# A change to a kernel

A Trainium2 kernel in Tile. Each change is traced through the code before it is run; then its result is given, and at the end why.

## The inputs

From the reference program:

~~~python
D_MODEL = 1024
BATCH = 1
SEQ = 256
DEPTH = 2
BLOCK = 128
A_HEADS = 8
A_HEAD_DIM = 64
A_WIDTH = A_HEADS * A_HEAD_DIM
DILATED = ((128, 1), (512, 4), (2048, 16))
B_WIDTH = D_MODEL - A_WIDTH
SCONV_WIDTH = 3
IN_SPLITS = (A_WIDTH, A_WIDTH, A_WIDTH, B_WIDTH, B_WIDTH, B_WIDTH)
IN_WIDTH = sum(IN_SPLITS)
RET_HEADS = 4
RET_KDIM = D_MODEL // RET_HEADS
RET_VDIM = 2 * D_MODEL // RET_HEADS
RET_CHUNK = 128
ROPE_BASE = 10000.0
D_FF = 2816
FFN_CONV_WIDTH = 3
EPS = 1e-6
N_EVEN = (DEPTH + 1) // 2
N_ODD = DEPTH // 2
CHUNK = 64
N_A = DEPTH // 2
N_B = DEPTH - N_A
POOL_WINDOWS = (2, 4, 8, 16)
N_POOL = len(POOL_WINDOWS)
POOL_GD = D_MODEL // N_POOL
N_HEADS = 8
QK_NOPE = 128
QK_ROPE = 64
V_DIM = 128
Q_RANK = 384
KV_RANK = 256
ROPE_THETA = 10000.0
ATTN_SCALE = 1.0 / math.sqrt(QK_NOPE + QK_ROPE)
Q_BLOCK = 128
N_GROUPS = 4
EXPERTS_PER_GROUP = 8
N_EXPERTS = N_GROUPS * EXPERTS_PER_GROUP
TOP_K = 2
D_EXPERT = 512
ROW_BLOCK = 256
_drawn_inputs = setup_inputs
def setup_inputs(seed=0):
    out = dict(first_inputs(seed))
    for name, value in second_inputs(seed + 1).items():
        if name != "x":
            out[name + "_2"] = value
    return out
def setup_inputs(seed=0):
    import zlib
    import numpy as np
    out = dict(_drawn_inputs(seed))
    spreads = {}
    factors = {'even_q_gain': 4.707,
     'even_k_gain': 4.775,
     'pool_norm_2': 3.025,
     'pool_b_2': 3.457,
     'pool_scale_2': 2.744,
     'kv_in_norm_2': 8.0,
     'kv_norm_2': 8.0,
     'attn_norm_2': 8.0,
     'q_norm_2': 8.0,
     'router_group_b_2': 21.436,
     'router_expert_b_2': 3.86,
     'final_norm_2': 8.104}
    for name, (base, spread) in spreads.items():
        noise = np.random.default_rng([zlib.crc32(name.encode()), seed]).standard_normal(out[name].shape)
        drawn = base * np.exp(spread * noise) if base else spread * noise
        out[name] = __import__('jax').numpy.asarray(drawn.astype(out[name].dtype))
    for name, factor in factors.items():
        out[name] = (out[name] * factor).astype(out[name].dtype)
    return out
~~~

## The kernel

This version passes the check below. Parts that the changes do not touch are left out, as marked.

~~~python
import math
from contextlib import ExitStack
import numpy as np
import concourse.bass as bass
import concourse.tile as tile
from concourse import mybir
from concourse._compat import with_exitstack
F32 = mybir.dt.float32
F32R = mybir.dt.float32r
I32 = mybir.dt.int32
BF16 = mybir.dt.bfloat16
AF = mybir.ActivationFunctionType
OP = mybir.AluOpType
AX = mybir.AxisListType
PSUM = bass.MemoryType.PSUM
P = 128
S = 256
NT = S // P
D = 1024
KT = D // P
EPS = 1e-6
N_FB = 22
N_E = 32
# ... lines 24 to 40 left out
NCOLS = _n
# ... lines 42 to 54 left out
        self.tiles = {}
# ... lines 56 to 91 left out
        V = self.nc.vector
# ... lines 93 to 121 left out
class Net:
    def __init__(self, ctx, tc, io, out, stop=None):
        self.tc, self.nc, self.io, self.out, self.stop = tc, tc.nc, io, out, stop
        self.keep = ctx.enter_context(tc.tile_pool(name="keep", bufs=1))
        self.ringp = ctx.enter_context(tc.tile_pool(name="ringp", bufs=1))
        self.wp = ctx.enter_context(tc.tile_pool(name="wp", bufs=1))
        self.ph = ctx.enter_context(tc.tile_pool(name="ph", bufs=1))
# ... lines 129 to 152 left out
    def w4(self, tag, shape, dt=F32):
        return self.ph.tile(shape, dt, name="w4" + tag, tag="w4" + tag)
    def t2(self, i, shape, dt=F32):
        return self.ph.tile(shape, dt, name=f"t2_{i}", tag=f"t2_{i}")
    def t1(self, i, shape, dt=F32):
        return self.ph.tile(shape, dt, name=f"t1_{i}", tag=f"t1_{i}")
    def small(self, name, shape, dt=F32, bufs=1):
        return self.sm.tile(shape, dt, name=name, tag=name, bufs=bufs)
    def col(self, name, i=0):
        o, _ = COLS[name]
        return self.cols[:, o + i:o + i + 1]
# ... lines 164 to 176 left out
        V = self.nc.vector
# ... lines 178 to 181 left out
        V.tensor_scalar(y, v.bitcast(I32), 1, None, op0=OP.arith_shift_right)
# ... lines 183 to 204 left out
        self.nc.vector.tensor_tensor(xs, ps, xs, op=OP.add)
# ... lines 206 to 241 left out
    def parts(self):
        return (self.ph.tile([P, KT, S], F32R, name="xh", tag="x8a"),
                self.ph.tile([P, KT, S], F32R, name="xl", tag="x8b"))
# ... lines 245 to 363 left out
    def start(self):
        nc, io = self.nc, self.io
        self.x = self.keep.tile([P, NT, D], F32, name="x")
        self.cols = self.keep.tile([P, NCOLS], F32, name="cols")
# ... lines 368 to 374 left out
        nc.sync.dma_start(self.cols, io["cols"])
# ... lines 376 to 387 left out
    def router_consts(self):
        nc, io = self.nc, self.io
        self.rw, self.rbias = [], []
        for l in range(2):
            w = self.keep.tile([P, KT, 36], F32, name=f"rw{l}")
            b = self.keep.tile([P, 36], F32, name=f"rb{l}")
            nc.gpsimd.dma_start(w, io["router_w"][l])
            nc.gpsimd.dma_start(b, io["router_b"][l:l + 1].to_broadcast([P, 36]))
            o, n = COLS[f"moe_r{l}"]
            nc.gpsimd.tensor_tensor(w, w, self.cols[:, o:o + n, None].to_broadcast([P, KT, 36]), op=OP.mult)
            self.rw.append(w)
            self.rbias.append(b)
    def by_512(self, bank, xh, xl, steps=True):
        ps = [bank() for _ in range(NT)]
        for kt in range(KT):
            wh, wl = self.sp.get()
            for tt in range(NT):
                ts = slice(tt * P, (tt + 1) * P)
                self.mm3(ps[tt], xh[:, kt, ts], xl[:, kt, ts], wh, wl, start=kt == 0, stop=kt == KT - 1)
# ... lines 407 to 426 left out
        V, A = self.nc.vector, self.nc.scalar
# ... lines 428 to 449 left out
    def even(self, hl):
        nc, V, A = self.nc, self.nc.vector, self.nc.scalar
# ... lines 452 to 456 left out
        z4 = self.w4("f", [P, 4 * S])
# ... lines 458 to 486 left out
        norm = [self.w4("a", [P, NT, 512]), self.w4("b", [P, NT, 512])]
        qkT = [self.w4("d", [P, 4, S]), self.w4("e", [P, 4, S])]
        def normed(i):
            for tt in range(NT):
                V.tensor_tensor(norm[i][:, tt, :].rearrange("p (h d) -> p h d", d=64),
                                qk[i][tt].rearrange("p (h d) -> p h d", d=64),
                                st["f"][:, tt, i, :, None].to_broadcast([P, 8, 64]), op=OP.mult)
# ... lines 494 to 507 left out
        v = self.w4("c", [P, NT, 512])
# ... lines 509 to 512 left out
        bh = self.w4("h", [P, 4, S], F32R)
        bl = self.w4("g", [P, 4, S], F32R)
        av = {}
        def head(h):
# ... lines 517 to 523 left out
            def values():
                if h == 0:
                    av["h"] = self.w4("a", [P, 4, S], F32R)
                    av["l"] = self.w4("b", [P, 4, S], F32R)
# ... lines 528 to 537 left out
        def conv(i, pc, pg):
            c1, t, y = (self.t1(n, [P, S]) for n in range(3))
# ... lines 540 to 555 left out
        for i in range(4):
            pc, pg = self.pb(), self.pb()
            for kt in range(KT):
                wh, wl = sp.get()
                for b, o in enumerate((pc[:, 0:S], pc[:, S:2 * S], pg[:, 0:S])):
                    c = slice(b * P, (b + 1) * P)
                    self.mm3(o, wh[:, c], wl[:, c], xh[:, kt, :], xl[:, kt, :],
                             start=kt == 0 and b != 1, stop=kt == KT - 1)
# ... lines 564 to 571 left out
    def ffn(self, l, hl, early=None, late=None):
        nc, V, A = self.nc, self.nc.vector, self.nc.scalar
        xh, xl = hl
        sp = self.sp
        us = [self.w4(t, [P, 2, S + 2]) for t in "abc"]
# ... lines 577 to 586 left out
        def act(j, ps):
            u = us[j % 3]
            y = self.t2(j % 2, [P, 2, S])
            s = self.t1(j % 2, [P, S])
            h = self.t2(2 + j % 4, [P, 2, 1, S], F32R)
            hid[j] = (h[:, 0], h[:, 1], 0)
            def scaled():
                V.tensor_tensor(u[:, :, 2:], ps.rearrange("p (a t) -> p a t", a=2),
                                st["rb"][:, None, :].to_broadcast([P, 2, S]), op=OP.mult)
# ... lines 596 to 610 left out
        for j in range(N_FB):
            ps = self.pb()
            for g in range(4):
                wh, wl = sp.get()
                for k in range(2):
                    kt = 2 * g + k
                    for gv in range(2):
                        c = slice((2 * k + gv) * P, (2 * k + gv + 1) * P)
                        self.mm3(ps[:, gv * S:(gv + 1) * S], wh[:, c], wl[:, c], xh[:, kt, :], xl[:, kt, :],
                                 start=kt == 0 and gv == 0, stop=kt == KT - 1)
# ... lines 621 to 643 left out
    def retention_consts(self):
        self.rot = self.w4("f", [P, 4, S])
        self.nc.gpsimd.dma_start(self.rot[:, 0:2, :], self.io["rot"])
        self.decay = self.w4("d", [P, 4, S])
        self.nc.gpsimd.dma_start(self.decay, self.io["decay"])
        self.router_consts()
    def retention(self, hl):
        nc, V, A = self.nc, self.nc.vector, self.nc.scalar
# ... lines 652 to 655 left out
        def got_rb(rb):
            V.tensor_tensor(self.rot[:, 2:4, :], self.rot[:, 0:2, :],
                            rb[:, None, :].to_broadcast([P, 2, S]), op=OP.mult)
# ... lines 659 to 675 left out
        for h in range(4):
            pq, pk = self.pb(), self.pb()
            for kt in range(KT):
                wh, wl = sp.get()
                for b in range(4):
                    c = slice(b * P, (b + 1) * P)
                    o = (pq, pk)[b // 2][:, (b % 2) * S:(b % 2 + 1) * S]
                    self.mm3(o, wh[:, c], wl[:, c], xh[:, kt, :], xl[:, kt, :],
                             start=kt == 0 and b % 2 == 0, stop=kt == KT - 1)
                sp.used()
                self.tick()
            qk = self.w4("a", [P, 2, 2, S])
            def rotated(i, ps):
                t = [self.t2(2 * i + j, [P, 2, S]) for j in range(2)]
                def products():
                    for j in range(2):
                        V.tensor_tensor(t[j], ps.rearrange("p (a t) -> p a t", a=2),
                                        self.rot[:, 2 + j:3 + j, :].to_broadcast([P, 2, S]), op=OP.mult)
# ... lines 694 to 699 left out
            v = self.w4("c", [P, NT, 512])
# ... lines 701 to 714 left out
            sg = self.w4("e", [P, NT, 512])
# ... lines 716 to 724 left out
            o = self.w4("g", [P, NT, 512])
# ... lines 726 to 740 left out
            def first_t(h=h, o=o):
                oT[h] = tuple(self.w4(t, [P, 4, S], F32R) for t in ("hb" if h < 3 else "af"))
# ... lines 743 to 749 left out
    def pool_consts(self):
        nc, io = self.nc, self.io
        self.win = [self.w4("d", [P, 4, PW]), self.w4("e", [P, 4, P])]
        nc.gpsimd.dma_start(self.win[0], io["win"][:, :4 * PW].rearrange("p (g t) -> p g t", g=4))
        nc.gpsimd.dma_start(self.win[1], io["win"][:, 4 * PW:].rearrange("p (g t) -> p g t", g=4))
        self.pb_row = self.w4("f", [1, D])
        self.ps_row = self.w4("g", [P, D])
        nc.gpsimd.dma_start(self.pb_row, io["pool_b"][0:1].rearrange("o g c -> o (g c)"))
        nc.gpsimd.dma_start(self.ps_row, io["pool_scale"].to_broadcast([P, D]))
        nc.gpsimd.tensor_tensor(self.pb_row, self.pb_row, self.ps_row[0:1, :], op=OP.mult)
    def pool_weights(self):
# ... lines 761 to 763 left out
        for half in range(2):
# ... lines 765 to 768 left out
            hi = self.w4("hc"[half], [P, 1024], F32R)
            lo = self.w4("ab"[half], [P, 1024], F32R)
# ... lines 771 to 776 left out
        nc, V = self.nc, self.nc.vector
# ... lines 778 to 811 left out
    def first_max(self, v, n, rev, tag):
        V = self.nc.vector
        m = self.small("fm_m" + tag, [P, NT])
        V.tensor_reduce(m, v, axis=AX.X, op=OP.max)
        hot = self.small("fm_h" + tag, [P, NT, n])
        for tt in range(NT):
            V.scalar_tensor_tensor(hot[:, tt, :], v[:, tt, :], m[:, tt:tt + 1], rev, op0=OP.is_equal, op1=OP.mult)
        k = self.small("fm_k" + tag, [P, NT])
        V.tensor_reduce(k, hot, axis=AX.X, op=OP.max)
        V.tensor_tensor(hot, rev[:, None, :].to_broadcast([P, NT, n]), k[:, :, None].to_broadcast([P, NT, n]),
                        op=OP.is_equal)
        return m, hot
    def route_turn(self):
        self.xT = self.ph.tile([P, KT, S], F32, name="xT", tag="x8a")
# ... lines 826 to 829 left out
                dst = self.xT[:, 2 * b:2 * b + 2, :]
                src = banks[b].rearrange("p (a t) -> p a t", a=2)
                if b % 2:
                    self.nc.vector.tensor_copy(dst, src)
                else:
                    self.nc.scalar.copy(dst, src)
            return lambda: None
        return turn
    def route(self, l):
        nc, V, A = self.nc, self.nc.vector, self.nc.scalar
        ps = self.pa()
        for half in range(2):
            for tt in range(NT):
                for kt in range(4 * half, 4 * half + 4):
                    self.mm(ps[:, tt * 36:(tt + 1) * 36], self.xT[:, kt, tt * P:(tt + 1) * P], self.rw[l][:, kt, :],
                            start=kt == 0 and tt == 0, stop=kt == KT - 1)
        for tt in range(NT):
            self.squares(tt)
        r = self.rstd()
        self.xg = self.ph.tile([P, NT, KT, P], F32, name="xg", tag="x8b")
        for tt in range(NT):
            A.activation(self.xg[:, tt], self.x[:, tt, :].rearrange("t (p k) -> t k p", k=KT), AF.Copy,
                         scale=r[:, tt:tt + 1])
        lg = self.small("lg", [P, NT, 36])
        for tt in range(NT):
            V.scalar_tensor_tensor(lg[:, tt, :], ps[:, tt * 36:(tt + 1) * 36], r[:, tt:tt + 1], self.rbias[l],
                                   op0=OP.mult, op1=OP.add)
        gl = lg[:, :, 0:4]
        m, ghot = self.first_max(gl, 4, self.cst("i4"), "g")
        ex = self.small("ex", [P, NT, 4])
        V.tensor_tensor(ex, gl, m[:, :, None].to_broadcast([P, NT, 4]), op=OP.subtract)
        A.activation(ex, ex, AF.Exp)
        el4 = self.small("el4", [P, NT, 4, 8])
        V.tensor_tensor(el4, lg[:, :, 4:36].rearrange("p t (g e) -> p t g e", g=4),
                        ghot[:, :, :, None].to_broadcast([P, NT, 4, 8]), op=OP.mult)
        el = self.small("el", [P, NT, 8])
        V.tensor_reduce(el, el4.rearrange("p t g e -> p t e g"), axis=AX.X, op=OP.add)
        l1, hot1 = self.first_max(el, 8, self.cst("i8"), "1")
        V.scalar_tensor_tensor(el, hot1, NEG, el, op0=OP.mult, op1=OP.add)
        l2, hot2 = self.first_max(el, 8, self.cst("i8"), "2")
        e2 = self.small("e2", [P, NT])
        V.tensor_tensor(e2, l2, l1, op=OP.subtract)
        A.activation(e2, e2, AF.Exp)
        A.preload_act_table(AF.Silu)
        oh = self.small("oh", [P, 2, NT, 4, 8])
        for c, hot in enumerate((hot1, hot2)):
            V.tensor_tensor(oh[:, c], ghot[:, :, :, None].to_broadcast([P, NT, 4, 8]),
                            hot[:, :, None, :].to_broadcast([P, NT, 4, 8]), op=OP.mult)
        both = self.small("both", [P, NT, 32])
        ohf = oh.rearrange("p c t g e -> p c t (g e)")
        V.tensor_tensor(both, ohf[:, 0], ohf[:, 1], op=OP.add)
        ps, tot = self.pa(), self.pa()
        tri, ones = self.cst("tri"), self.ones
        self.mm(ps[:, 0:64], tri, both.rearrange("p t e -> p (t e)"), stop=False)
        self.mm(ps[:, 32:64], ones, both[:, 0, :], start=False)
        for tt in range(NT):
            self.mm(tot[:, 0:32], ones, both[:, tt, :], start=tt == 0, stop=tt == 1)
        den = self.small("den", [P, NT])
        V.tensor_reduce(den, ex, axis=AX.X, op=OP.add)
        t = self.small("e2p", [P, NT])
        V.tensor_scalar(t, e2, 1.0, None, op0=OP.add)
        V.tensor_tensor(den, den, t, op=OP.mult)
        V.reciprocal(den, den)
        self.gate = self.small("gate", [P, NT, 2])
        V.tensor_copy(self.gate[:, :, 0], den)
        V.tensor_tensor(self.gate[:, :, 1], den, e2, op=OP.mult)
        pos = self.small("pos", [P, NT, 32])
        V.tensor_tensor(pos, ps[:, 0:64].rearrange("p (t e) -> p t e", t=NT),
                        self.cst("ebase")[:, None, :].to_broadcast([P, NT, 32]), op=OP.add)
        V.tensor_tensor(ohf, ohf, pos[:, None, :, :].to_broadcast([P, 2, NT, 32]), op=OP.mult)
        self.place = self.small("place", [P, NT, 2])
        V.tensor_reduce(self.place.rearrange("p t c -> p c t"), ohf, axis=AX.X, op=OP.add)
        return tot
    def counts(self, tot):
        V = self.nc.vector
        self.places = self.small("places", [P, 16, 4])
        V.tensor_tensor(self.places, self.place.rearrange("p t c -> p (t c)")[:, None, :].to_broadcast([P, 16, 4]),
                        self.cst("pbase")[:, :, None].to_broadcast([P, 16, 4]), op=OP.subtract)
        cmax = self.small("cmax", [1, 1])
        V.tensor_reduce(cmax, tot[0:1, 0:32], axis=AX.X, op=OP.max)
# ... lines 910 to 916 stand in the diff
        slot = self.cst("slot")
        for tt in range(NT):
            V.tensor_scalar(t[:, tt, :], slot, place[:, 2 * tt:2 * tt + 1], None, op0=OP.is_equal)
# ... lines 920 to 926 stand in the diff
            for k in range(4):
# ... lines 928 to 937 stand in the diff
        for n in range(4):
            V.tensor_scalar(b[:, n, :], self.cst("slot"), place[:, n:n + 1], g[:, n:n + 1],
# ... lines 940 to 945 stand in the diff
        wT = self.t2(4 + i % 3, [P, S])
        self.nc.scalar.copy(wT, ps[:, :S])
        return wT
    def hidden(self, pg, pu):
        s = self.t2(1, [P, 512])
        self.nc.scalar.activation(s, pg, AF.Silu)
        h = self.t2(2, [P, 4, P])
        self.nc.vector.tensor_tensor(h.rearrange("s k p -> s p k"), s.rearrange("s (p k) -> s p k", k=4),
                                     pu.rearrange("s (p k) -> s p k", k=4), op=OP.mult)
        return h
    def hidden_t(self, h):
        ps = self.pb()
        for k in range(4):
            self.transpose(ps[:, k * P:(k + 1) * P], h[:, k, :])
        hT = self.t2(3, [P, 4, P])
        self.nc.scalar.copy(hT, ps.rearrange("p (k s) -> p k s", k=4))
        return hT
    def overflow(self, l, over, i):
        nc, V = self.nc, self.nc.vector
        rv = nc.values_load(over[0:1, 0:1], min_val=0, max_val=1)
        place = self.small("oplace", [P, 4])
        cur = self.small("ocur", [P, 4])
        with self.tc.If(rv > 0):
            V.tensor_copy(place, self.place.rearrange("p t c -> p (t c)"))
            with self.tc.For_i(0, N_E, 2) as e0:
                def load(w, k, e, i):
                    t = self.w4("gh"[self.ow % 2], [P, 1024])
                    self.ow += 1
                    src = self.io[w][l][bass.ds(e0 + e, 1)].rearrange("o (p k) f -> p (o k f)", k=k)
                    nc.gpsimd.dma_start(t, src[:, i * 1024:(i + 1) * 1024])
                    return t
# ... lines 977 to 984 stand in the diff
                        for b in range(4):
                            for e in range(2):
                                t = load(wn, 8, e, b)
                                for k in range(2):
                                    self.mm(ps[64 * e:64 * e + 64, :], xg[:, 2 * b + k, 64 * e:64 * e + 64],
                                            t[:, k * 512:(k + 1) * 512], start=b + k == 0, stop=b == 3 and k == 1)
                        gu.append(ps)
                    hT = self.hidden_t(self.hidden(*gu))
                    py = [self.pb() for _ in range(2)]
                    for k in range(4):
                        for e in range(2):
                            t = load("e_down", 4, e, k)
                            for c in range(2):
                                self.mm(py[c][64 * e:64 * e + 64, :], hT[:, k, 64 * e:64 * e + 64],
                                        t[:, c * 512:(c + 1) * 512], start=k == 0, stop=k == 3)
                    y = self.w4("f", [P, D])
                    for c in range(2):
                        V.tensor_copy(y[:, c * 512:(c + 1) * 512], py[c])
                    for tt in range(NT):
                        for c in range(2):
                            ps = self.pb()
                            self.mm(ps, wT[:, tt * P:(tt + 1) * P], y[:, c * 512:(c + 1) * 512])
                            xs = self.x[:, tt, c * 512:(c + 1) * 512]
                            V.tensor_tensor(xs, ps, xs, op=OP.add)
                V.tensor_scalar(place, place, -512.0, None, op0=OP.add)
    def moe(self, l):
        nc, V, A, T = self.nc, self.nc.vector, self.nc.scalar, self.nc.tensor
        base = self.moe_first[l]
        n_pair = N_E // 2
        tot = self.route(l)
        acc = [[self.pa() for _ in range(2)] for _ in range(NT)]
        xg, wT, y = {}, {}, {}
# ... lines 1017 to 1033 stand in the diff
                        for e in range(2):
# ... lines 1035 to 1044 stand in the diff
                        part(i - 1, tt, c)
            hT = self.hidden_t(h)
            py = [self.pb() for _ in range(2)]
            for b in range(2):
                n = c0 + 8 + 2 * b
                t = [self.ring.get(n + e, n) for e in range(2)]
                for k in range(2):
                    for c in range(2):
                        for e in range(2):
                            self.mm(py[c][64 * e:64 * e + 64, :], hT[:, 2 * b + k, 64 * e:64 * e + 64],
                                    t[e][:, k * 1024 + c * 512:k * 1024 + (c + 1) * 512],
                                    start=b + k == 0, stop=b + k == 2)
            y[i] = self.w4("cd"[i % 2], [P, D])
            A.copy(y[i][:, 0:512], py[0])
            V.tensor_copy(y[i][:, 512:], py[1])
            if i == OVER_AT:
                self.overflow(l, over, i + 2)
        last = n_pair - 1
        if l == 0:
            self.sp = self.sp2
            self.sp.fill()
            hl, turn = self.split_turn(None)
            def block(half, n):
                for tt in range(NT):
                    part(last, tt, half)
            self.close(acc, 1, block, turn)
            return hl
        fin = self.w4("e", [P, D])
        nc.gpsimd.dma_start(fin, self.io["final_norm"][None, :].to_broadcast([P, D]))
        for tt in range(NT):
            for c in range(2):
                part(last, tt, c)
                self.residual(tt, c, acc[tt][c])
            self.squares(tt)
            r = self.rstd(tt)
            o = self.w4("gh"[tt], [P, D])
            for c in range(2):
                cs = slice(c * 512, (c + 1) * 512)
                V.scalar_tensor_tensor(o[:, cs], self.x[:, tt, cs], r, fin[:, cs], op0=OP.mult, op1=OP.mult)
                nc.sync.dma_start(self.out[0, tt * P:(tt + 1) * P, cs], o[:, cs])
    def rope(self, x1, x2, o1, o2, cos, sin, t):
        V = self.nc.vector
        V.tensor_tensor(t[0], x1, cos, op=OP.mult)
        V.tensor_tensor(t[1], x2, sin, op=OP.mult)
        V.tensor_tensor(t[2], x2, cos, op=OP.mult)
        V.tensor_tensor(t[3], x1, sin, op=OP.mult)
        V.tensor_tensor(o1, t[0], t[1], op=OP.subtract)
        V.tensor_tensor(o2, t[2], t[3], op=OP.add)
    def mla(self, hl):
        nc, V, A = self.nc, self.nc.vector, self.nc.scalar
        sp = self.sp
        ts = [slice(t * P, (t + 1) * P) for t in range(NT)]
        cos = self.cst("cos").rearrange("p (t d) -> p t d", t=NT)
        sin = self.cst("sin").rearrange("p (t d) -> p t d", t=NT)
        A.preload_act_table(AF.Exp)
        xh, xl = hl
        st = {}
        self.chain(*self.norms(st), wait=2)
        def down(n):
            ps = [self.pa() for _ in range(NT)]
            for kt in range(KT):
                wh, wl = sp.get()
                for tt in range(NT):
                    self.mm3(ps[tt][:, :n], xh[:, kt, ts[tt]], xl[:, kt, ts[tt]], wh[:, :n], wl[:, :n],
                             start=kt == 0, stop=kt == KT - 1)
                sp.used()
                self.tick()
            return ps
        def normed(ps, n, tag, outs):
            ss = self.small("ml_s" + tag, [P, NT])
            f = {}
            def squares():
                for tt in range(NT):
                    A.activation(self.junk[:, :n], ps[tt][:, :n], AF.Square, scale=st["r"][:, tt:tt + 1],
                                 accum_out=ss[:, tt:tt + 1])
            def roots():
                V.tensor_scalar(ss, ss, 1.0 / n, EPS, op0=OP.mult, op1=OP.add)
                f["f"] = self.rsqrt(ss, NT, "m" + tag)
                V.tensor_tensor(f["f"], f["f"], st["r"], op=OP.mult)
            def scaled():
# ... lines 1125 to 1145 left out
        cT4 = self.w4("a", [P, 2, 2, S], F32R)
# ... lines 1147 to 1150 left out
        rt = [self.t1(i, [P, NT, 32]) for i in range(4)]
# ... lines 1152 to 1165 left out
        cqT = [self.w4("b", [P, 3, S], F32R), self.w4("c", [P, 3, S], F32R)]
# ... lines 1167 to 1174 left out
        for g in range(2):
            t = self.w4("de"[g], [P, 4, S])
# ... lines 1177 to 1188 left out
        for g in range(2):
            t = self.w4("fg"[g], [P, NT, 512])
# ... lines 1191 to 1208 left out
        qrT = self.w4("a", [P, 4, S])
        def rope_q(tt):
            x = pr[tt].rearrange("p (h j d) -> p h j d", h=8, j=2)
            o = qr[tt].rearrange("p (h j d) -> p h j d", h=8, j=2)
            cb = cos[:, tt:tt + 1, :].to_broadcast([P, 8, 32])
            sb = sin[:, tt:tt + 1, :].to_broadcast([P, 8, 32])
            t = [self.t1(i, [P, 8, 32]) for i in range(4)]
# ... lines 1216 to 1224 left out
        def q_part(g):
            if g == 0:
                st["q"] = self.w4("h", [P, 4, S])
# ... lines 1228 to 1245 left out
        def head(h):
# ... lines 1247 to 1257 left out
            def values():
                if h == 0:
                    st["oh"] = self.ph.tile([P, KT, S], F32R, name="oh", tag="x8a")
                    st["ol"] = self.ph.tile([P, KT, S], F32R, name="ol", tag="x8b")
# ... lines 1262 to 1361 left out
def _layout(inputs):
# ... lines 1363 to 1367 left out
    cols = {
# ... lines 1369 to 1380 left out
    for l in range(2):
        cols[f"ffn_norm{l}"] = by_p(a["ffn_norm"][l][:, None])
        cols[f"conv{l}"] = a["ffn_conv_w"][l].reshape(3, 44, P).transpose(2, 0, 1)
        cols[f"moe_r{l}"] = by_p(a["ffn_norm_2"][l][:, None])
        cols[f"moe_g{l}"] = a["ffn_norm_2"][l].reshape(P, KT)
    packed = np.zeros((P, NCOLS), np.float32)
    for name, (o, w) in COLS.items():
        packed[:, o:o + w] = cols[name].reshape(P, w)
    io["cols"] = packed
# ... lines 1390 to 1392 left out
    chb = w[:, :, 1536:].reshape(P, KT, 3, 4, P)[:, :, [1, 2, 0]]
# ... lines 1394 to 1400 left out
    qk = np.stack([by_p(a["ret_wq"][0]).reshape(P, KT, 4, 256), by_p(a["ret_wk"][0]).reshape(P, KT, 4, 256)], axis=3)
# ... lines 1402 to 1407 left out
    up = a["ffn_w_up"].reshape(2, KT, P, 2, N_FB, P).transpose(0, 4, 2, 1, 3, 5)
# ... lines 1409 to 1442 left out
~~~

## The check

Each version is built for the chip and then run in the instruction-level simulator with its race detector on. The run must end, and the outputs must be finite and agree with the reference within bounds. A version can fail by a data race, a semaphore race, a deadlock, NaN or inf, wrong values, a read of memory that it has not written, or a refusal by the build. The simulator fills memory that was never written with NaN and refuses most reads of bytes that still belong to an earlier tile. Tile gives a tile its slot at its first write; tiles of one tag take their slots in the order in which the code first writes them, while other ready work may be reordered; a deadlock over slots is found when the kernel is built.

## Change 1, to the kernel above

~~~diff
--- before.py
+++ after.py
@@ -910,7 +910,7 @@
         over = self.small("over", [1, 1], I32)
         V.tensor_scalar(over, cmax, float(CAP), None, op0=OP.is_gt)
         return over
-    def gather(self, l, place, i, tag=None):
+    def hot(self, place):
         V = self.nc.vector
         hot = self.t1(1, [P, NT, P])
         t = self.t1(0, [P, NT, P])
@@ -920,7 +920,9 @@
         for tt in range(NT):
             V.scalar_tensor_tensor(hot[:, tt, :], slot, place[:, 2 * tt + 1:2 * tt + 2], t[:, tt, :],
                                    op0=OP.is_equal, op1=OP.add)
-        xg = self.w4(tag or "ab"[i % 2], [P, KT, P])
+        return hot
+    def gather(self, l, hot, tag):
+        xg = self.w4(tag, [P, KT, P])
         o, _ = COLS[f"moe_g{l}"]
         for b in range(2):
             ps = self.pb()
@@ -928,10 +930,11 @@
                 for tt in range(NT):
                     self.mm(ps[:, k * P:(k + 1) * P], self.xg[:, tt, 4 * b + k, :], hot[:, tt, :],
                             start=tt == 0, stop=tt == NT - 1)
-            V.tensor_tensor(xg[:, 4 * b:4 * b + 4, :], ps.rearrange("p (k s) -> p k s", k=4),
-                            self.cols[:, o + 4 * b:o + 4 * b + 4, None].to_broadcast([P, 4, P]), op=OP.mult)
+            self.nc.vector.tensor_tensor(xg[:, 4 * b:4 * b + 4, :], ps.rearrange("p (k s) -> p k s", k=4),
+                                         self.cols[:, o + 4 * b:o + 4 * b + 4, None].to_broadcast([P, 4, P]),
+                                         op=OP.mult)
         return xg
-    def shares(self, place, i):
+    def shares(self, place):
         V = self.nc.vector
         b = self.t2(0, [P, 4, P])
         g = self.gate.rearrange("p t c -> p (t c)")
@@ -940,6 +943,8 @@
                             op0=OP.is_equal, op1=OP.mult)
         w = self.t1(2, [P, NT, P])
         V.tensor_tensor(w, b[:, 0:4:2, :], b[:, 1:4:2, :], op=OP.add)
+        return w
+    def shares_t(self, w, i):
         ps = self.pb()
         for tt in range(NT):
             self.transpose(ps[:, tt * P:(tt + 1) * P], w[:, tt, :])
@@ -977,8 +982,8 @@
                 self.ow = 0
                 for rnd in range(1, S // CAP):
                     V.tensor_scalar(cur, place, float(-CAP * rnd), None, op0=OP.add)
-                    xg = self.gather(l, cur, 0, "e")
-                    wT = self.shares(cur, i)
+                    xg = self.gather(l, self.hot(cur), "e")
+                    wT = self.shares_t(self.shares(cur), i)
                     gu = []
                     for wn in ("e_gate", "e_up"):
                         ps = self.pb()
@@ -1017,17 +1022,22 @@
         def part(i, tt, c):
             self.mm(acc[tt][c], wT[i][:, tt * P:(tt + 1) * P], y[i][:, c * 512:(c + 1) * 512],
                     start=i == 0, stop=i == n_pair - 1)
-        xg[0] = self.gather(l, self.place.rearrange("p t c -> p (t c)"), 0)
+        xg[0] = self.gather(l, self.hot(self.place.rearrange("p t c -> p (t c)")), "a")
         over = self.counts(tot)
-        wT[0] = self.shares(self.places[:, 0, :], 0)
+        w = self.shares(self.places[:, 0, :])
         for i in range(n_pair):
             g = xg.pop(i)
             c0 = base + 12 * i
+            more = i + 1 < n_pair
             gu = []
-            for w in range(2):
+            if i:
+                wT[i] = self.shares_t(w, i)
+            if more:
+                hot = self.hot(self.places[:, i + 1, :])
+            for m in range(2):
                 ps = self.pb()
                 for b in range(2):
-                    n = c0 + 4 * w + 2 * b
+                    n = c0 + 4 * m + 2 * b
                     t = [self.ring.get(n + e, n) for e in range(2)]
                     for k in range(4):
                         kt = 4 * b + k
@@ -1035,10 +1045,13 @@
                             self.mm(ps[64 * e:64 * e + 64, :], g[:, kt, 64 * e:64 * e + 64],
                                     t[e][:, k * 512:(k + 1) * 512], start=kt == 0, stop=kt == KT - 1)
                 gu.append(ps)
+                if m == 0 and i == 0:
+                    wT[i] = self.shares_t(w, i)
+            if more:
+                w = self.shares(self.places[:, i + 1, :])
             h = self.hidden(*gu)
-            if i + 1 < n_pair:
-                xg[i + 1] = self.gather(l, self.places[:, i + 1, :], i + 1)
-                wT[i + 1] = self.shares(self.places[:, i + 1, :], i + 1)
+            if more:
+                xg[i + 1] = self.gather(l, hot, "ab"[(i + 1) % 2])
             if i:
                 for tt in range(NT):
                     for c in range(2):
~~~

### Trace

1. The diff, hunk by hunk.
   - `gather` is split. `hot(place)` writes `t` (tag `t1_0`) and `hot` (tag `t1_1`) and returns `hot`.
   - `gather(l, hot, tag)` now only writes `xg` (tag `w4`+tag) from two `pb` banks. Its multiply is spelled `self.nc.vector`.
   - `shares` is split. `shares(place)` writes `b` (`t2_0`) and `w` (`t1_2`) and returns `w`. `shares_t(w, i)` transposes into a `pb` bank and copies to `wT` (`t2_{4+i%3}`).
   - `overflow` calls the four halves in the order hot, gather, shares, shares_t, with `xg` on tag `w4e`.
   - The `moe` prologue builds `xg[0]` and `w` for pair 0, without the transpose.
   - The `moe` loop runs `shares_t(w, i)` at the top for i > 0, or after the gate matmuls for i = 0. It runs `hot(i+1)` before the matmuls, `shares(i+1)` after them and `gather(i+1)` after `hidden`. The loop variable `w` becomes `m`.

2. Names first. Does the new value `w` collide with the old loop index? The index is now `m`, and `n = c0 + 4 * m + 2 * b` uses it. For i = 0, `w` comes from `w = self.shares(self.places[:, 0, :])`. For i = 1 it comes from `w = self.shares(self.places[:, i + 1, :])` at i = 0. At i = 15 `more` is false, so neither `hot` nor `w` is rebuilt, and `shares_t(w, 15)` uses the `w` made at i = 14. In `shares_t`, `w` has shape [P, NT, P] and `w[:, tt, :]` is 128×128. Every name has a writer before its reader.

3. Tag `t1_1` (`hot`) in the main loop. The prologue's tile is read by the matmuls of gather(0). At i = 0, `hot(places[:, 1])` takes the slot once those matmuls are done, and is read by `gather(l, hot, "b")` in the same iteration. At i = 7, hot(8) follows gather(7) of iteration 6. At i = 14, hot(15) is the last. Each tile's last reader stands before the next tile's first write, and the same holds for `t` on `t1_0`, whose readers are inside `hot`. Within the main loop these slots turn over.

4. Tag `w4a`/`w4b` (`xg`). At i = 0, xg[0] is on `a` and is read by the matmuls; gather(1) takes `b`. At i = 1, gather(2) takes `a`, with xg[0] finished. This matches the former `"ab"[i % 2]`.

5. Tag `t2_{4+i%3}` (`wT`). wT[i] is written in iteration i and read by `part(i, ...)` in iteration i+1, the last by the closing `part(last, ...)`. wT[3] reuses the slot of wT[0], read in iteration 1. The overflow at pair i uses index i+2, the slot of wT[i-1], whose `part(i - 1, tt, c)` was issued earlier in iteration i. That slot is available.

6. PSUM for i = 0. The gate bank is open in `gu`, then `shares_t` takes another `pb` bank, which the ScalarE copy frees, and then the up bank follows. How many `pb` banks there are lies in omitted lines. `hidden_t` and `py` together already need three in succession in the passing code, and here only two are held beside a short one, so no bank count required earlier is plainly exceeded. The transposes target their own bank, so the gate accumulation group keeps its bits.

7. Operand legality. `b` and `w` are SBUF tiles; the transposes read SBUF on TensorE and write PSUM; the copy out is on ScalarE, which the Trainium skill's PSUM page allows to read PSUM. The moved multiply has one PSUM input, `ps`, and one SBUF input, within that page's limit of one PSUM tensor input for a VectorE instruction.

8. Tag `t1_2` (`w`) in the main loop without overflow. At i = 0, w(0) is read by `shares_t(w, 0)` after the gate matmuls, and w(1) is written after both matmul groups. At i = 7, `shares_t(w, 7)` stands at the top, then w(8) is written. Each slot turn is served by an earlier reader. Note that w(i+1) now stays live from the middle of iteration i to the top of iteration i+1, whereas formerly its transposes directly followed its write.

9. Does anything take `t1_2` inside that longer life? The end of iteration i contains `if i == OVER_AT: self.overflow(l, over, i + 2)`. The overflow body runs `wT = self.shares_t(self.shares(cur), i)`, and `shares` asks for `self.t1(2, [P, NT, P])`: tag `t1_2` again. The pool is `tc.tile_pool(name="ph", bufs=1)`, and `t1` passes no `bufs`, so there is one slot.

10. Running iteration i = OVER_AT by hand:
    - w(i) is released by `shares_t(w, i)` at or near the top.
    - w(i+1) is written to the `t1_2` slot by `w = self.shares(self.places[:, i + 1, :])`.
    - `hidden`, `gather(i+1)`, the parts, the down projection and the copies to `y[i]` follow; none reads w(i+1).
    - `overflow` is then traced. Its `hot(cur)` takes `t1_0` and `t1_1`, whose readers are past (step 3). Its `shares(cur)` needs `t1_2`, still held by w(i+1).
    - The only readers of w(i+1) are the transposes of `shares_t(w, i + 1)` at the top of iteration i+1, after the `If`.

11. Could the scheduler hoist those transposes ahead of the `If` to free the slot? They write `ps = self.pb()`, requested after every `pb` bank of the overflow body, beginning with the one in `gather(l, self.hot(cur), "e")`. Tiles of one tag are first written in code order, so if the `pb` banks share a tag, as a rotating helper suggests, that bank cannot be written before the overflow's banks, the `gu` and `py` ones among them. Those banks sit in an `If`, whose contents are scheduled as one unit that outside instructions cannot enter. The overflow waits for the transposes and the transposes wait for the overflow: a cycle over slots. The definition of `pb` is omitted, yet even with another tagging the readers would have to move from after a conditional containing a `For_i` to before it.

12. Does a false runtime condition avoid it? No: `with self.tc.If(rv > 0):` and its loop are built whatever `rv` is, so slots must be assigned to the body when the kernel is built. In the old order w(i+1) was already transposed before `overflow`, which is why the slot was open then.

13. Does OVER_AT escape this? Its value is not printed. Only at i = 15, where `more` is false, would no w(i+1) be pending. The argument `i + 2` picks a `wT` slot apart from those of pairs i and i+1, and keeping apart from that of pair i+1 only matters where pair i+1 exists, so an earlier pair is likely.

14. The remaining place, `hot(i+1)` across the overflow: gather(i+1) precedes it, so `t1_1` is free. Likewise `b` on `t2_0` is consumed inside `shares`.

15. Weighing. Values, shapes and the main loop's slots hold. The one fault is the lifetime of w(i+1) on single-buffered `t1_2`, which now spans the overflow block that requests the same tag. It does not depend on data. The expected result is a slot deadlock found at build; the residual doubt is the unprinted OVER_AT and `pb`.

Verdict before the run: it deadlocks (chance of passing: 6 in 100).

### Result

The version deadlocked.

~~~text
DeadlockException: Deadlock detected!
Tile t1_2_8789 (needed by I-8742, BassTileConditionalBlock from kernel.py::973) is waiting for a slot of tag 't1_2' (without tag= or offset=, a tile's tag is its name) of pool 'ph' (bufs=1); all of that tag's slots are held by t1_2_8659.
If the tiles on a line above must be live at the same time, raise bufs= for their tag or give some of them another tag.
  line 1452, in kernel: with tile.TileContext(nc) as tc:
~~~

## Trying a fix

Steps 9 and 10 found this fault. `t1_2_8659` is the waiting `w` of pair i + 1, and `t1_2_8789` is the overflow's own `w`, inside block I-8742, with bufs=1. The overflow needs another slot; `t1_3`, equally large in `rope_q`, already exists.

~~~diff
--- before.py
+++ after.py
@@ -935,5 +935,5 @@
                                          op=OP.mult)
         return xg
-    def shares(self, place):
+    def shares(self, place, n=2):
         V = self.nc.vector
         b = self.t2(0, [P, 4, P])
@@ -942,5 +942,5 @@
             V.tensor_scalar(b[:, n, :], self.cst("slot"), place[:, n:n + 1], g[:, n:n + 1],
                             op0=OP.is_equal, op1=OP.mult)
-        w = self.t1(2, [P, NT, P])
+        w = self.t1(n, [P, NT, P])
         V.tensor_tensor(w, b[:, 0:4:2, :], b[:, 1:4:2, :], op=OP.add)
         return w
@@ -984,5 +984,5 @@
                     V.tensor_scalar(cur, place, float(-CAP * rnd), None, op0=OP.add)
                     xg = self.gather(l, self.hot(cur), "e")
-                    wT = self.shares_t(self.shares(cur), i)
+                    wT = self.shares_t(self.shares(cur, 3), i)
                     gu = []
                     for wn in ("e_gate", "e_up"):
~~~

The block no longer asks for `t1_2`, so the pending `w` may wait across it for its transposes. Tag `t1_3` already holds 256 float32 values per partition in `rope_q`, so the space total should not grow. No printed expert-phase line holds `t1_3`. The loop variable `n` inside `shares` would clash only if it were rebound before the tile is requested. Chance of passing: 50 in 100.

The patched version deadlocked.

~~~text
DeadlockException: Deadlock detected!
Tile t1_3_8789 (needed by I-8742, BassTileConditionalBlock from kernel.py::973) is waiting for a slot of tag 't1_3' (without tag= or offset=, a tile's tag is its name) of pool 'ph' (bufs=1); all of that tag's slots are held by t1_3_8659.
If the tiles on a line above must be live at the same time, raise bufs= for their tag or give some of them another tag.
  line 1452, in kernel: with tile.TileContext(nc) as tc:
~~~

### A second try, on top of the first

The first cause stands, but the patch fell short. The message now names `t1_3_8659` as holder and `t1_3_8789` as the tile that block I-8742 needs: both tiles moved to the other tag together. The new parameter `n` of `shares` is rebound by `for n in range(4):`, which builds `b` before the slot is requested. After that loop `n` is 3 whatever the caller passed, so `self.t1(n, [P, NT, P])` asks for `t1_3` in the main loop as well as in the overflow. The pending `w` of pair i + 1 again holds the only slot until its transposes after the `If`. The repair has to keep the caller's number through the loop, so the parameter needs a name of its own. The main loop then stays on `t1_2` and the overflow alone takes `t1_3`.

~~~diff
--- before.py
+++ after.py
@@ -935,5 +935,5 @@
                                          op=OP.mult)
         return xg
-    def shares(self, place, n=2):
+    def shares(self, place, at=2):
         V = self.nc.vector
         b = self.t2(0, [P, 4, P])
@@ -942,5 +942,5 @@
             V.tensor_scalar(b[:, n, :], self.cst("slot"), place[:, n:n + 1], g[:, n:n + 1],
                             op0=OP.is_equal, op1=OP.mult)
-        w = self.t1(n, [P, NT, P])
+        w = self.t1(at, [P, NT, P])
         V.tensor_tensor(w, b[:, 0:4:2, :], b[:, 1:4:2, :], op=OP.add)
         return w
~~~

With `at` untouched by the loop, `shares(cur, 3)` gets `t1_3`, while the pending `w` keeps `t1_2` until the next iteration. The overflow's `w` is read by its own transposes, so its slot turns over within the body. The other tags that the body takes have readers before the block. What remains is a left-out user of `t1_3`, or a later slot conflict that this deadlock hid; both look unlikely. Chance of passing: 90 in 100.

The patched version passed the check.

The run confirms that `t1_2` for the main loop and `t1_3` for the overflow's `w` clear the deadlock, so the patch cures the fault; it was not run on a chip. Every part of the change is kept. The first forecast's "The block no longer asks for `t1_2`" was true, but its condition about `n` was met: the loop left `n` at 3 for both callers. Its conclusion that the pending `w` may wait across the block was therefore false, because that `w` then held `t1_3` itself. That no left-out line holds `t1_3` there was guessed, and this check met no such conflict.

## Why change 1 failed

Tiles of one tag that are live at the same time need as many slots as there are tiles, or different tags. The rule comes from the message, and step 9's `bufs=1` leaves one slot. Before the change each `w` was transposed inside the `shares` call that wrote it, so none was pending at the overflow. A tag separates two lifetimes only if its number reaches the request: here the loop inside the helper rebound the parameter before the request and gave every caller the same tag.

On a chip. The build stops while the instructions are being ordered, so no program exists and nothing reaches a chip.

The trace in hindsight. Step 10 decided it; steps 9 and 12 supply the single slot and the build-time block, and they hold. Step 11 leaned on the omitted `pb` for why the transposes could not be hoisted, and step 13 guessed at the unprinted `OVER_AT`; the result shows that a `w` was pending at the block, so neither offered an escape. Step 6 left the `pb` count open; the patched version keeps that order and passed, which settles it for the check. No second fault of the change appeared: the first try's deadlock was the same clash, carried to `t1_3` by the patch's own reused name.

To carry over. When a helper is split so that its tile outlives the call, list every request for the same tag between the new write and the moved read, those inside conditional blocks included, and check that the tag has a slot for each tile that is live at the same time. When a parameter picks the tag, check that nothing in the helper rebinds its name before the request.
